# A change to a kernel

A Trainium2 kernel in raw Bass. Each change is traced through the code before it is run; then its result is given, and at the end why.

## The inputs

From the reference program:

~~~python
D_MODEL = 1024
BATCH = 1
SEQ = 1024
DEPTH = 1
DEC_BATCH = 8
DEC_SEQ = 4
PAST_LEN = 512
PAGE_SIZE = 128
N_BRANCH = 4
BRANCH_W = D_MODEL // 4
H_A = 4
HD_A = BRANCH_W // H_A
Q_BLOCK = 128
SB_BIAS_INIT = -8.0
H_B = 4
DK_B = BRANCH_W // H_B
DV_B = BRANCH_W // H_B
CHUNK_B = 64
W_C = BRANCH_W
H_C = 4
CONV_C = 4
RG_C = 8.0
W_D = BRANCH_W
POOL_WINDOWS = (2, 4, 8, 16)
POOL_G = len(POOL_WINDOWS)
POOL_HIST = max(POOL_WINDOWS) - 1
D_FF = 2816
CONV_F = 3
D_PLE = 256
EPS = 1e-6
IN_SIZES = (BRANCH_W,) * 10 + (N_BRANCH * D_MODEL,)
F32 = jnp.float32
kernel_name = 'hybrid_sb_hgrn2_rglru_pool_decoder_step'
~~~

The reference program's inputs, by name, type and shape:

~~~text
x_prompt: float32 [1, 1024, 1024]
x_sample: float32 [8, 4, 1024]
cache_k: float32 [1, 40, 128, 4, 64]
cache_v: float32 [1, 40, 128, 4, 64]
state_hgrn: float32 [1, 8, 4, 64, 64]
state_rglru_h: float32 [1, 8, 256]
state_rglru_conv: float32 [1, 8, 3, 256]
state_pool: float32 [1, 8, 15, 256]
state_ffn_conv: float32 [1, 8, 2, 5632]
page_table: int32 [8, 4]
p_prompt: float32 [1, 1, 1024, 256]
p_sample: float32 [1, 8, 4, 256]
norm_mix: float32 [1, 1024]
w_in: float32 [1, 1024, 6656]
q_norm: float32 [1, 64]
k_norm: float32 [1, 64]
sb_bias: float32 [1, 4]
lb_logits: float32 [1, 256]
hgrn_norm: float32 [1, 64]
conv_c_w: float32 [1, 4, 256]
conv_c_b: float32 [1, 256]
w_rg_a: float32 [1, 4, 64, 64]
b_rg_a: float32 [1, 256]
w_rg_x: float32 [1, 4, 64, 64]
b_rg_x: float32 [1, 256]
lam: float32 [1, 256]
w_pool: float32 [1, 4, 64, 64]
pool_scale: float32 [1, 256]
w_branch: float32 [1, 4, 256, 1024]
w_out: float32 [1, 1024, 1024]
norm_ffn: float32 [1, 1024]
w_up: float32 [1, 1024, 5632]
conv_f_w: float32 [1, 3, 5632]
conv_f_b: float32 [1, 5632]
w_down: float32 [1, 2816, 1024]
norm_ple: float32 [1, 1024]
w_ple_gate: float32 [1, 1024, 1024]
w_ple: float32 [1, 256, 1024]
~~~

## The kernel

This version passes the check below. Parts that the changes do not touch are left out, as marked.

~~~python
from contextlib import ExitStack
import numpy as np
import concourse.bass as bass
from concourse import mybir
F32 = mybir.dt.float32
F32R = mybir.dt.float32r
I32 = mybir.dt.int32
ALU = mybir.AluOpType
ACT = mybir.ActivationFunctionType
ds = bass.ds
P = 128
D = 1024
SEQ = 1024
DB, DL = 8, 4
NS = DB * DL
T = SEQ + NS
KD = D // P
# ... lines 18 to 21 left out
PAST = PAGES * P
# ... lines 23 to 27 left out
CH = 128
NCH = SEQ // CH
# ... lines 30 to 33 left out
XD, GC, GB, QA = range(8, 16, 2)
# ... lines 35 to 45 left out
LEVELS = (64, 32, 16, 8, 4, 2, 1)
NL = len(LEVELS) + 1
# ... lines 48 to 53 left out
PAR, NPAR = table(("norm_mix", KD), ("norm_ffn", KD), ("norm_ple", KD), ("conv_c_w", 8), ("conv_c_b", 2),
                  ("b_rg_a", 2), ("b_rg_x", 2), ("lam", 2), ("pool_scale", 2), ("q_norm", 1), ("k_norm", 1),
# ... lines 56 to 72 left out
SPLITS = ZB + FILLS
MLO, ULO = SPLITS, SPLITS + 4 * LATE
PLACES = (("states0", 2), ("levels0", 8), ("out0", 3), ("start1", 4), ("states1", 2), ("levels1", 8), ("out1", 2),
          ("norms", 6), ("steps", 13))
# ... lines 77 to 87 stand in the diff
def item_of(n):
    return n if n < SAMPLE_ITEM else n + 1
TURNS = [0]
for s_ in range(ITEMS):
# ... lines 92 to 94 left out
def parts(place):
    first = 0
    for name, n in PLACES:
        if name == place:
            return range(first, first + n)
        first += n
    assert False, place
assert sum(n for _, n in PLACES) == 3 * FILLS
USERS = ("XC0", "XC1", "XD0", "XD1", "GC0", "GC1", "C00", "C01", "FB0", "FB1", "D0", "D1", "QB0", "QB1", "C10", "C11",
         "IB0", "IB1", "GB0", "GB1", "VA0", "VA1")
RING = ("XD0", "XD1", "GC0", "GC1", "FB0", "FB1", "QB0", "QB1", "IB0", "IB1", "GB0", "GB1", "VA0", "VA1")
# ... lines 106 to 133 left out
def program(nc, a, o):
    with ExitStack() as ctx:
# ... lines 136 to 138 left out
        def S(name):
            if name not in sems:
                sems[name] = ctx.enter_context(nc.semaphore(name))
            return sems[name]
# ... lines 143 to 147 left out
        small = sb("small", [P, 96])
# ... lines 149 to 151 left out
        BIG = sb("BIG", [P, 16 * T + NR])
# ... lines 153 to 155 left out
        Z = BIG[:, 0:16 * T].rearrange("p (c t) -> p c t", c=16)
        R0 = 16 * T
        ps = [ctx.enter_context(nc.psum_tensor(f"ps{s}", [P, 1536], F32)) for s in range(2)]
        pst = [ctx.enter_context(nc.psum_tensor(f"pst{s}", [P, 512], F32)) for s in range(2)]
# ... lines 160 to 165 left out
        def pc(name, j=0, n=1):
            return par[:, PAR[name] + j:PAR[name] + j + n]
# ... lines 168 to 186 left out
        xs = Region().take(KD, T)
# ... lines 188 to 190 left out
        SS, SQ, RS = Z[:, XD + 1, :], Z[:, GC:GC + 2, :], Z[:, QA, :]
# ... lines 192 to 206 left out
        FB = r.take(2, T)
        QB = r.take(2, T)
        XC = FB
# ... lines 210 to 213 left out
        Sall = r.take(NCH, P)
# ... lines 215 to 218 left out
        KF, QF = Z[:, GC:GC + 2, :], Z[:, QA:QA + 2, :]
# ... lines 220 to 244 left out
        MIX = r.take(KD, T)
# ... lines 246 to 256 left out
        ACC = Region(r.at - R0 + 4 * KD * P).take(T)
        Hh, Hl = rounded("Hh", -8 * T, KD, T), rounded("Hl", 0, KD, T)
# ... lines 259 to 290 left out
        def slab(s):
            return ps[s].rearrange("p (g t) -> p g t", g=3)[:, :, 0:SPAN]
        def spans(x):
            return (x.rearrange("p o (g t) -> p (o g) t", g=3) if len(x.shape) == 3 else
                    x.rearrange("p (g t) -> p g t", g=3))
# ... lines 296 to 303 left out
        def _(sp):
# ... lines 305 to 309 left out
            for k in range(KD):
                if k < len(ZW_PIECES):
                    z_weights(k)
                sp.dma_start(xs[:, k, :], a["x"][k]).then_inc(S(f"x_in{X_SEMS[k]}"), 16)
# ... lines 314 to 330 left out
            def out(name, src, idx=None):
                nonlocal outs
                dst = o[name] if idx is None else o[name][idx]
                sp.dma_start(dst, src).then_inc(S("stored"), 16)
                outs += 16
            def z_wait(user):
                sp.wait_ge(S(f"z_free{USERS.index(user) % 2}"), USERS.index(user) // 2 + 1)
            sp.wait_ge(S("xc_done"), 2)
# ... lines 339 to 341 left out
            sp.wait_ge(S("xc_done"), 4)
# ... lines 343 to 352 left out
            sp.dma_start(spill[0], Z[:, XD:XD + 2, :]).then_inc(S("d_rows"), 16)
            sp.wait_ge(S("c_scanned"), 2)
            sp.wait_ge(S("c_out"), 2)
            sp.dma_start(spill[1], Z[:, GC:GC + 2, :]).then_inc(S("c_rows"), 16)
# ... lines 357 to 377 left out
            sp.dma_start(Z[:, KA:KA + 2, :], gates[0:2].rearrange("n p t -> p n t")).then_inc(S("zk_in0"), 16)
            sp.dma_start(Z[:, QA:QA + 2, :], gates[2:4].rearrange("n p t -> p n t")).then_inc(S("zk_in1"), 16)
            sp.wait_ge(S("pt_in"), 16)
            def page_in(n):
                src, dst = ("ck", kp) if n < DB else ("cv", vp)
# ... lines 383 to 415 left out
            sp.dma_start(Z[:, XD:XD + 2, :], spill[0]).then_inc(S("d_rows"), 16)
            sp.wait_ge(S("page_used"), 2 * DB)
            sp.dma_start(Z[:, GC:GC + 2, :], spill[1]).then_inc(S("c_rows"), 16)
# ... lines 419 to 505 left out
        def _(pe):
# ... lines 507 to 517 left out
            def fill(p, halves=(0, 1)):
                u, part = divmod(p, 3)
                if 0 in halves:
                    if part == 0:
                        pe.wait_ge(S("w_lo"), ZB + u + 1)
                    if fill_before(p):
                        pe.wait_ge(S("gate_out"), fill_before(p))
# ... lines 525 to 549 left out
            for k in range(KD):
                if k in (0, 2, 4):
                    pe.wait_ge(S("zw_lo"), k // 2 + 1)
                pe.wait_ge(S("h_hi"), k + 1)
# ... lines 554 to 558 left out
                pe.wait_ge(S("h_lo"), k + 1)
# ... lines 560 to 573 left out
            def slot_of(user):
                n = USERS.index(user)
                pe.wait_ge(S(f"z_free{n % 2}"), n // 2)
                return n % 2
            def block_z(user):
                r = RING.index(user)
                pe.wait_ge(S("w_lo"), r + 1)
                w = (gate_u[:, 0], gate_u[:, 1]) if user == "GC0" else (Uh[:, r % 2], Ul[:, r % 2])
                dense3(slot_of(user), w, (chunks(Hh), chunks(Hl)), KD, ("h_lo", KD) if user == "GC0" else None)\
                    .then_inc(S("z_done"), 1)
            def unit(user, w, x, ready):
                pe.wait_ge(S("cd_ready"), ready)
                whole(slot_of(user), w, x).then_inc(S("cd_done"), 1)
            def turned_v(n, x):
                for g in range(3):
                    m = 3 * n + g
                    if m >= 2:
                        pe.wait_ge(S("vt_free"), m - 1)
                    for c in range(4 * g, min(4 * g + 4, NCH + 1)):
                        w = P if c < NCH else NS
                        ins = nc.tensor.transpose(pst[m % 2][0:w, (c % 4) * P:(c % 4) * P + P], x[:, c * P:c * P + w],
# ... lines 595 to 601 stand in the diff
                        slot_of(("XD0", "XD1")[s])
                        pe.wait_ge(S("w_lo"), s + 1)
                    for w, x in ((Uh, Hh), (Uh, Hl), (Ul, Hh)):
                        for g, (t0, n) in enumerate(SPANS):
                            ins = nc.tensor.matmul(psb(3 * s + g), w[:, s, k], x[:, k, t0:t0 + n],
                                                   start=(k == 0 and w is Uh and x is Hh),
                                                   stop=(k == KD - 1 and w is Ul))
                    if k == KD - 1:
                        ins.then_inc(S("z_done"), 1)
# ... lines 611 to 618 left out
            block_z("FB1")
            for i in range(2):
                unit(f"D{i}", wpool[:, i], Z[:, XD + i], 3 + i)
# ... lines 622 to 627 left out
            pe.wait_ge(S("z_free0"), USERS.index("IB0") // 2 + 1)
            turned_v(0, turn[:, 0])
            block_z("GB0")
            pe.wait_ge(S("z_free1"), USERS.index("IB1") // 2 + 1)
# ... lines 632 to 635 left out
            for i in range(2):
                pe.wait_ge(S(f"z_free{i}"), USERS.index(f"VA{i}") // 2 + 1)
                turned_v(2 + i, turn[:, i])
            pe.wait_ge(S("vt_free"), 12)
            for i in range(2):
# ... lines 641 to 696 left out
                pe.wait_ge(S("b_afree"), 4 * NL * (i + 1))
# ... lines 698 to 719 left out
                pe.wait_ge(S("gate_out"), parts(f"out{i}")[-1] + 1)
# ... lines 721 to 725 left out
            for j in range(4):
                if j == 0:
                    pe.wait_ge(S("gate_out"), parts("norms")[-2] + 1)
# ... lines 729 to 761 left out
            def transposes(s):
# ... lines 763 to 765 left out
                for g in range(TURNS[s], TURNS[s + 1]):
                    if g >= 2:
                        pe.wait_ge(S("a_tfree"), g - 1)
                    elif g == 0:
                        pe.wait_ge(S("gate_out"), parts("norms")[-1] + 1)
# ... lines 771 to 792 left out
            def filler_free(s):
                done = [f for f in FILL_STEPS if f < s]
                if done:
                    pe.wait_ge(S("gate_out"), parts("steps")[len(done) - 1] + 1)
# ... lines 797 to 1035 left out
        def _(act):
            link = Link(act, S("act_chain"))
            def rstd(src, dst):
                link(nc.scalar.activation(spans(dst), src, ACT.Ln, bias=epsc))
                return nc.scalar.activation(dst, dst, ACT.Exp, scale=-0.5)
            epsc = small[:, 90:91]
            def z_high(p):
                k0, k1 = ZW_PIECES[p]
                act.wait_ge(S(("zk_in0", "zk_in1", "zw_in")[p]), 16)
                nc.scalar.activation(zh[:, :, k0:k1], zw[:, :, k0:k1], ACT.Copy).then_inc(S("zw_hi"), 1)
            act.preload_act_table_set("natural_log_exp_and_others")
            act.wait_ge(S("lam_steps"), 1)
            act.wait_ge(S("params_in"), 16)
            for k in range(KD):
# ... lines 1050 to 1052 left out
                nc.scalar.activation(Hh[:, k], xs[:, k, :], ACT.Copy, scale=pc("norm_mix", k)).then_inc(S("h_hi"), 1)
                if k >= 2:
                    act.wait_ge(S("n1_ss"), k - 1)
                nc.scalar.activation(SQ[:, k % 2], xs[:, k, :], ACT.Square).then_inc(S("n1_sq"), 1)
# ... lines 1057 to 1069 stand in the diff
                    act.wait_ge(S("zc_done"), 3 + k)
# ... lines 1071 to 1080 stand in the diff
                if i:
                    act.wait_ge(S("c_scanned"), i)
                for g, (dst, bias) in enumerate(((cR, "b_rg_a"), (cI, "b_rg_x"))):
                    act.wait_ge(S("cd_done"), (1, 5)[i] + g)
                    nc.scalar.activation(spans(dst), slab(g), ACT.Sigmoid, bias=pc(bias, i)).then_inc(S(f"z_free{g}"), 1)
                for g in range(2):
                    z_wait(f"C{i}{g}")
            def decay(i):
                link(nc.scalar.activation(cA, cR, ACT.Exp, scale=small[:, 20 + i:21 + i]))
                nc.scalar.activation(cB, cA, ACT.Square).then_inc(S("c_a"), 1)
                nc.scalar.activation(cR, cR, ACT.Tanh, scale=small[:, 22 + i:23 + i]).then_inc(S("c_a"), 1)
# ... lines 1092 to 1094 left out
            def gelu(i):
                z_wait(f"GC{i}")
                nc.scalar.activation(Z[:, GC + i, :], Z[:, GC + i, :], ACT.Gelu_apprx_tanh).then_inc(S("c_gelu"), 1)
            def turned_v(n):
                for g in range(3):
                    m = 3 * n + g
                    act.wait_ge(S("vt_done"), m + 1)
                    j, t0, nt, w = (n + 2) % 4, 4 * g, (4, 4, 1)[g], (P, P, NS)[g]
                    nc.scalar.activation(VT[0:w, t0:t0 + nt, j * P:j * P + P],
# ... lines 1104 to 1119 stand in the diff
                nc.scalar.activation(spans(Z[:, XD + i, :]), slab(i), ACT.Copy, scale=pc("pool_scale", i))\
                    .then_inc(S(f"z_free{i}"), 1)
            for i in range(2):
                z_out(f"QB{i}", QB[:, i])
            rates(1)
            decay(1)
            z_out("IB0", turn[:, 0])
            root(1)
            gelu(1)
            z_out("IB1", turn[:, 1])
            act.wait_ge(S("pool_read"), 2)
            turned_v(0)
            z_out("GB0", Z[:, GB, :])
            turned_v(1)
            z_out("GB1", Z[:, GB + 1, :])
            def gate_out(p):
                act.wait_ge(S("gate_done"), p + 1)
                if p >= 2:
                    act.wait_ge(S(f"gate_stored{p % 2}"), 16 * (p // 2))
                nc.scalar.activation(gstage[:, p % 2], psb(fill_bank(p)), ACT.Copy).then_inc(S("gate_out"), 1)
                act.wait_ge(S("gate_out"), p + 1)
                act.dma_start(gates[p // 3, :, (p % 3) * PART:(p % 3) * PART + PART], gstage[:, p % 2])\
                    .then_inc(S(f"gate_stored{p % 2}"), 16)
            def before(i):
                f, q, g = FB[:, i], QB[:, i], Z[:, GB + i, :]
                if i == 0:
                    act.wait_ge(S("d_rows"), 16)
                    for user in ("FB0", "QB0", "GB0"):
                        z_wait(user)
                    for user in ("FB1", "QB1", "GB1"):
                        z_wait(user)
# ... lines 1151 to 1159 left out
                nc.scalar.activation(f, f, ACT.Sigmoid, scale=-1.0).then_inc(S("b_acts"), 1)
# ... lines 1161 to 1165 left out
                nc.scalar.activation(bE, b, ACT.Exp).then_inc(S("b_acts"), 1)
                nc.scalar.activation(bdec[:, 0:8], b[:, CH - 1:SEQ:CH], ACT.Exp).then_inc(S("b_acts"), 1)
                nc.scalar.activation(bdec[:, 8:16], b[:, SEQ + DL - 1:T:DL], ACT.Exp).then_inc(S("b_acts"), 1)
                act.wait_ge(S("b_pre"), 7 * i + 5)
                nc.scalar.activation(bE, bd_, ACT.Exp, scale=-1.0).then_inc(S("b_acts"), 1)
                if i:
                    for p in parts("start1")[2:]:
                        gate_out(p)
            for i in range(2):
                before(i)
                if i == 0:
                    for j in range(2):
                        z_out(f"VA{j}", turn[:, j])
                    for j in range(2):
                        turned_v(2 + j)
                    act.wait_ge(S("c_rows"), 16)
                for g in range(3):
                    act.wait_ge(S("b_tdone"), 3 * i + g + 1)
                    w = min(4, NCH + 1 - 4 * g) * P
# ... lines 1185 to 1193 stand in the diff
                    if l == 0:
                        act.wait_ge(S("b_u"), i + 1)
                    dv = bd_[:, 0:nt].rearrange("p (n h m) -> p n h m", h=2, m=m)
                    kv = KF[:, l % 2, 0:nt].rearrange("p (n h m) -> p n h m", h=2, m=m)
# ... lines 1198 to 1205 stand in the diff
                act.wait_ge(S("b_factors"), 7 * (i + 1))
                nc.scalar.activation(bE[:, 0:SEQ], ps[0][:, 0:SEQ], ACT.Square).then_inc(S("b_osq"), 1)
                nc.scalar.activation(bE[:, SEQ:T], pst[1][:, 0:NS], ACT.Square).then_inc(S("b_osq"), 1)
                for p in parts(f"out{i}"):
                    gate_out(p)
                act.wait_ge(S("b_ms"), i + 1)
                rstd(slab(1), bE).then_inc(S("b_rs"), 1)
            def a_rs(j):
# ... lines 1214 to 1216 left out
                rstd(slab(j % 2), nrs[j % 2]).then_inc(S("a_rs"), 1)
            order = (KA, KA + 1, QA, QA + 1)
            for p in parts("norms")[:-1]:
                gate_out(p)
            act.wait_ge(S("b_over"), 2)
            for j in range(4):
# ... lines 1223 to 1225 left out
                nc.scalar.activation(nsq[j % 2], Z[:, order[j], :], ACT.Square).then_inc(S("a_sq"), 1)
# ... lines 1227 to 1230 left out
            nc.scalar.activation(spans(nrs[1]), slab(1), ACT.Ln, bias=epsc).then_inc(S("a_ln"), 1)
            act.wait_ge(S("a_ln"), 1)
            nc.scalar.activation(nrs[1], nrs[1], ACT.Exp, scale=-0.5).then_inc(S("a_rs"), 1)
# ... lines 1234 to 1253 left out
            def turned(s):
                n = head_of(s)
                for g in range(TURNS[s], TURNS[s + 1]):
                    j0 = 4 * (g - TURNS[s])
                    act.wait_ge(S("a_tdone"), g + 1)
                    if n is None:
                        dst, src = (wTs, pst[g % 2][:, 0:PAST]) if j0 == 0 else (wTn, pst[g % 2][0:NS, 0:P])
                    else:
# ... lines 1262 to 1264 left out
                        dst, src = wT[n % 3][:, j0 * P:j0 * P + w], pst[g % 2][:, 0:w]
                    nc.scalar.activation(dst, src, ACT.Copy).then_inc(S("a_tfree"), 1)
            for s in range(ITEMS + 3):
# ... lines 1268 to 1273 left out
                if s - 2 == SCORES_AT[0]:
                    act.wait_ge(S("as_sc"), 1)
                    nc.scalar.activation(sc[:, 0:PAST], ps[1][:, 1024:1024 + PAST], ACT.Copy).then_inc(S("as_out"), 1)
# ... lines 1277 to 1285 left out
            def late_high(i, v):
                act.wait_ge(S(f"uw_in{v % 2}"), i * (16 * LATES[v % 2]) + 16 * (v // 2 + 2))
                nc.scalar.activation(Uh[:, v % 2], uraw[:, v % 2], ACT.Copy).then_inc(S("late_hi"), 1)
            def branch_high(i, q):
                act.wait_ge(S("mw_in"), i * 32 + (16 * q + 16))
                wait_prior(act, S("m_proj"), i * 8 - 4 if q == 0 else i * 8)
                nc.scalar.activation(mwh[:, q], mwb, ACT.Copy).then_inc(S("mw_hi"), 1)
            def row_high(u):
# ... lines 1294 to 1298 left out
                for r_ in range(2):
                    nc.scalar.activation(Bh[:, 2 * n + r_], Z[:, BRANCH_AT[n] + r_, :], ACT.Copy).then_inc(S("b_hi"), 1)
# ... lines 1301 to 1326 left out
            def tile_high(r, half):
                act.wait_ge(S(f"uw_in{half}"), r * 16 + 16 * (4 * LATES[half] + 2))
                nc.scalar.activation(Uh[:, half], uraw[:, half], ACT.Copy).then_inc(S("late_hi"), 1)
            for k in range(KD):
# ... lines 1331 to 1336 left out
                nc.scalar.activation(Hh[:, k], mixed(k), ACT.Copy).then_inc(S("mix_hi"), 1)
            def spread(c, scale, done):
# ... lines 1339 to 1341 left out
                nc.scalar.activation(nh(c), raw[:, c], ACT.Copy).then_inc(S("n_hi"), 1)
# ... lines 1343 to 1357 left out
            nc.scalar.activation(nRS, nRS, ACT.Exp, scale=-0.5).then_inc(S("norm_rs"), 1)
            act.wait_ge(S("tables_in"), 64)
            def u_round(i, last=False):
# ... lines 1361 to 1363 left out
                for q in range(2):
                    for half in range(2):
# ... lines 1366 to 1377 left out
                        nc.scalar.activation(fo[:, :, 0:2], src[:, SEQ - 2:SEQ].rearrange("p (o e) -> p o e", o=1),
                                             ACT.Copy).then_inc(S(f"u_read{half}"), 1)
# ... lines 1380 to 1385 left out
                        if q == 1 and half == 0:
# ... lines 1387 to 1391 left out
                            else:
                                wait_prior(act, S("d_done"), i * PIECES)
                                nc.scalar.activation(Dh, draw, ACT.Copy).then_inc(S("d_hi"), 1)
# ... lines 1395 to 1410 left out
            nc.scalar.activation(Dh[:, :, FIRST_D:KD], draw[:, :, FIRST_D:KD], ACT.Copy).then_inc(S("d_hi"), 1)
# ... lines 1412 to 1419 left out
            for q in range(2):
                nc.scalar.activation(Dh[:, :, q:q + 1], draw[:, :, q:q + 1], ACT.Copy).then_inc(S("d_hi"), 1)
            act.wait_ge(S("pe_in"), 16)
            nc.scalar.activation(Gh, V, ACT.Copy).then_inc(S("mix_hi"), 1)
# ... lines 1424 to 1427 left out
            nc.scalar.activation(nRS, nRS, ACT.Exp, scale=-0.5).then_inc(S("norm_rs"), 1)
            def p_round(i, last=False):
                for q in range(2):
                    act.wait_ge(S("p_gate"), i * 2 + (q + 1))
                    if not last:
                        act.wait_ge(S(f"uw_in{q}"), i * 16 + 16 * (4 * LATES[q] + PLE + 3))
                        nc.scalar.activation(Uh[:, q], uraw[:, q], ACT.Copy).then_inc(S("late_hi"), 1)
                    act.wait_ge(S("p_gfree"), i * 2 + (q + 1))
                    nc.scalar.activation(sigp[:, q], sigp[:, q], ACT.Sigmoid).then_inc(S("p_sig"), 1)
                    if not last:
                        act.wait_ge(S(f"u_done{q}"), i + (PLE + 1))
                        src = draw[:, :, q + 2:q + 3] if isinstance(i, int) else draw[:, :, ds(i * 2 + (q + 2), 1)]
                        nc.scalar.activation(Dh[:, :, q:q + 1], src, ACT.Copy).then_inc(S("d_hi"), 1)
            rounds(act, 3, p_round)
            p_round(3, True)
        @block.vector
        def _(dve):
            v = nc.vector
# ... lines 1446 to 1451 stand in the diff
                v.tensor_tensor(zl[:, :, k0:k1], zw[:, :, k0:k1], zh[:, :, k0:k1].bitcast(F32), ALU.subtract)\
                    .then_inc(S("zw_lo"), 1)
            def x_low(k):
                dve.wait_ge(S("h_hi"), k + 1)
                v.scalar_tensor_tensor(Hl[:, k], xs[:, k, :], pc("norm_mix", k), Hh[:, k].bitcast(F32), ALU.mult,
                                       ALU.subtract).then_inc(S("h_lo"), 1)
            def sum_square(k):
# ... lines 1459 to 1461 left out
                else:
                    dve.wait_ge(S("n1_ss"), k)
                    v.tensor_tensor(SS, SS, SQ[:, k % 2], ALU.add).then_inc(S("n1_ss"), 1)
            for k in range(KD):
                if k < len(ZW_PIECES):
                    z_low(k)
                x_low(k)
# ... lines 1469 to 1492 stand in the diff
            link(v.reciprocal(p_, p_))
            link(v.tensor_tensor(s_, e_, p_, ALU.mult))
            link(v.tensor_tensor(s2, s_, s_, ALU.mult))
            link(v.tensor_scalar(p_, s2, 1.0 / 17, None, ALU.mult))
            for n in range(7, 0, -1):
                link(v.scalar_tensor_tensor(p_, p_, 1.0 / (2 * n + 1), s2, ALU.add, ALU.mult))
            link(v.tensor_scalar(p_, p_, 1.0, 2.0, ALU.add, ALU.mult))
            link(v.tensor_tensor(p_, p_, s_, ALU.mult))
            link(v.tensor_tensor(p_, p_, small[:, 0:2], ALU.add))
# ... lines 1502 to 1507 stand in the diff
                x, y = XC[:, i], cX[:, i]
                w = [pc("conv_c_w", 2 * j + i) for j in range(4)]
                link(v.tensor_copy(cext[:, :, 0:3], chist[:, i]),
                     v.tensor_copy(cext[:, :, 3:7], x[:, SEQ:T].rearrange("p (b t) -> p b t", b=DB)))
                ys = y[:, SEQ:T].rearrange("p (b t) -> p b t", b=DB)
                link(v.tensor_scalar(y[:, 0:SEQ], x[:, 0:SEQ], w[3], pc("conv_c_b", i), ALU.mult, ALU.add),
                     v.tensor_scalar(ys, cext[:, :, 3:7], w[3], pc("conv_c_b", i), ALU.mult, ALU.add))
                for j in (2, 1, 0):
                    d = 3 - j
# ... lines 1517 to 1525 stand in the diff
                dEs = dE[:, HIST + SEQ:EXT].rearrange("p (b t) -> p b t", b=DB)
                if i == 0:
                    dve.wait_ge(S("h_lo"), 2 * KD)
# ... lines 1529 to 1532 left out
                src, dst = dE, dF
                for w in ((1, 2), (1, 2, 4, 8))[i]:
                    top = w == (2, 8)[i]
                    if top:
                        link(v.tensor_tensor(dst[HD:P, 2 * w - 1:EXT], src[HD:P, 2 * w - 1:EXT],
                                             src[HD:P, w - 1:EXT - w], ALU.add),
                             v.tensor_copy(dst[0:HD, HIST:EXT], src[0:HD, HIST:EXT]))
                    else:
                        link(v.tensor_tensor(dst[:, 2 * w - 1:EXT], src[:, 2 * w - 1:EXT], src[:, w - 1:EXT - w],
                                             ALU.add))
                    src, dst = dst, src
# ... lines 1544 to 1551 left out
                dve.sem_inc(S("cd_ready"), 1)
                dve.sem_inc(S("pool_read"), 1)
            for i in range(2):
                dve.wait_ge(S("c_a"), 2 * i + 2)
                v.scalar_tensor_tensor(cB, cB, 1.0, cR, ALU.add, ALU.mult).then_inc(S("c_1ma2"), 1)
# ... lines 1557 to 1567 left out
                v.tensor_tensor(Z[:, GC + i, :], Z[:, GC + i, :], cX[:, i], ALU.mult).then_inc(S("c_out"), 1)
# ... lines 1569 to 1573 left out
            for i in range(2):
# ... lines 1575 to 1580 left out
                v.tensor_tensor_scan(b, rmask, b, 0.0, ALU.mult, ALU.add).then_inc(S("b_pre"), 1)
# ... lines 1582 to 1592 left out
                link(v.tensor_tensor(dp, bp, bp[:, :, CH - 1:CH].to_broadcast([P, NCH, CH]), ALU.subtract),
                     v.tensor_tensor(dss, bs, bs[:, :, DL - 1:DL].to_broadcast([P, DB, DL]), ALU.subtract))
# ... lines 1595 to 1598 left out
                for bb in range(DB):
                    ins = v.tensor_scalar(vbd[0:NS, bb, :], VT[0:NS, NCH, HW + i * P:HW + i * P + P],
# ... lines 1601 to 1607 left out
                dve.wait_ge(S("vt_free"), 12)
                UBp = QF[:, 1, 0:NCH * P].rearrange("p (c m) -> p c m", c=NCH)
                bdb = cc("bd").rearrange("p (o m) -> p o m", o=1).to_broadcast([P, NCH, P])
                up = ps[0][:, 0:SEQ].rearrange("p (c m) -> p c m", c=NCH)
# ... lines 1612 to 1623 stand in the diff
                    for bb in range(DB):
                        v.scalar_tensor_tensor(vbd[:, bb, :], S0[:, bb, :], bdec[:, 8 + bb:9 + bb], vbd[:, bb, :],
                                               ALU.mult, ALU.add).then_inc(S("b_states"), 1)
                def differences(l, m):
                    if l:
                        dve.wait_ge(S("b_exps"), 2 * (len(LEVELS) * i + l))
                    nt = T if m <= 2 else SEQ
                    bv = b[:, 0:nt].rearrange("p (n w) -> p n w", w=2 * m)
                    dv = bd_[:, 0:nt].rearrange("p (n w) -> p n w", w=2 * m)
                    if l >= 2:
                        dve.wait_ge(S("b_adone"), 4 * (NL * i + l - 1))
                    if l >= 7:
                        dve.wait_ge(S("b_sdone"), 6 * i + 2 * (l - 6))
                    v.tensor_tensor(dv, bv, bv[:, :, m - 1:m].to_broadcast([P, nt // (2 * m), 2 * m]), ALU.subtract)\
                        .then_inc(S("b_diff"), 1)
                def factors(l, m):
                    nt = T if m <= 2 else SEQ
                    dve.wait_ge(S("b_exps"), 2 * (len(LEVELS) * i + l + 1))
                    if l == 0:
                        dve.wait_ge(S("vt_free"), 12)
                    def halves(x):
                        return x[:, 0:nt].rearrange("p (n h m) -> p n h m", h=2, m=m)
                    kv = halves(KF[:, l % 2])[:, :, 0, :]
                    link(v.tensor_tensor(kv, kv, halves(kk)[:, :, 0, :], ALU.mult),
                         v.tensor_tensor(halves(QF[:, l % 2])[:, :, 1, :], halves(qq)[:, :, 1, :],
                                         halves(bE)[:, :, 1, :], ALU.mult))
                    dve.sem_inc(S("b_factors"), 1)
                def select(l):
                    n = NL * i + l
                    for g in range(4):
                        cg, hh = divmod(g, 2)
                        dve.wait_ge(S("b_adone"), 4 * n + g + 1)
                        bank = ps[hh][:, cg * 512:cg * 512 + 512].rearrange("p (c m) -> p c m", c=4)
                        v.copy_predicated(att[:, 4 * cg:4 * cg + 4, hh, :],
                                          masks[:, l:l + 1, :].to_broadcast([P, 4, P]), bank).then_inc(S("b_afree"), 1)
                    if l >= 5:
                        for hh in range(2):
# ... lines 1661 to 1673 stand in the diff
                dve.wait_ge(S("b_odone"), i + 1)
                dve.wait_ge(S("b_osq"), 2 * i + 2)
                link(v.tensor_tensor(gg[:, 0:SEQ], gg[:, 0:SEQ], ps[0][:, 0:SEQ], ALU.mult),
                     v.tensor_tensor(gg[:, SEQ:T], gg[:, SEQ:T], pst[1][:, 0:NS], ALU.mult))
                dve.wait_ge(S("b_rs"), i + 1)
                dve.wait_ge(S("states_stored"), i + 1)
                link(v.scalar_tensor_tensor(gg, gg, pc("hgrn_norm"), bE, ALU.mult, ALU.mult))
# ... lines 1681 to 1686 left out
            for j in range(4):
                dve.wait_ge(S("a_rs"), j + 1)
                if j < 2:
                    link(v.scalar_tensor_tensor(Z[:, KA + j, :], Z[:, KA + j, :], pc("k_norm"), rs[j % 2], ALU.mult,
                                                ALU.mult))
                else:
                    link(v.scalar_tensor_tensor(Z[:, QA + j - 2, :], Z[:, QA + j - 2, :], pc("q_norm"), rs[j % 2],
# ... lines 1694 to 1749 left out
            def mixed_low(k):
                dve.wait_ge(S("mix_hi"), k + 1)
                v.tensor_tensor(Ml[:, k], mixed(k), Hh[:, k].bitcast(F32), ALU.subtract).then_inc(S("mix_lo"), 1)
            def row_low(u):
                n = TURN_OF[u]
                for r_ in range(2):
                    dve.wait_ge(S("b_hi"), 2 * u + r_ + 1)
                    v.tensor_tensor(Bl[:, BRANCH_AT[n] - 8 + r_], Z[:, BRANCH_AT[n] + r_, :],
                                    Bh[:, 2 * n + r_].bitcast(F32), ALU.subtract).then_inc(S("b_lo"), 1)
            def m_round(i, last=False):
# ... lines 1760 to 1763 left out
                for u in range(8):
# ... lines 1765 to 1779 left out
                    else:
                        dst = ACC if n < 3 else MIX[:, KD - 1] if last and u == 7 else sig
                        v.tensor_tensor(dst, ACC, sig, ALU.add).then_inc(S("m_added"), 1)
# ... lines 1783 to 1789 left out
            def low(c, done):
                dve.wait_ge(S("n_hi"), done + c + 1)
                v.tensor_tensor(Fl[:, c], raw[:, c], nh(c).bitcast(F32), ALU.subtract).then_inc(S("n2_h"), 1)
            for c in range(KD):
# ... lines 1794 to 1796 left out
                v.tensor_tensor(spans(X[:, c]), spans(X[:, c]), slab(q), ALU.add).then_inc(S("r_added"), 1)
                low(c, 0)
                if c < KD - 1:
# ... lines 1800 to 1802 left out
                    else:
                        dve.wait_ge(S("r_ss"), c)
                        v.tensor_tensor(nSS, nSS, nSQ, ALU.add).then_inc(S("r_ss"), 1)
            def add_down(n):
                x = X[:, n // 3, (n % 3) * SPAN:(n % 3) * SPAN + SPAN]
                v.tensor_tensor(x, x, psb(DOWN_BANKS[n % 8]), ALU.add).then_inc(S("d_added"), 1)
            dve.wait_ge(S("tables_in"), 64)
            def u_round(i):
                first, last = isinstance(i, int) and i == 0, isinstance(i, int) and i == 10
                for q in range(2):
# ... lines 1813 to 1823 left out
                    for half in range(2):
# ... lines 1825 to 1827 left out
                        elif half == 0:
                            dve.wait_ge(S("norm_rs"), 2)
# ... lines 1830 to 1836 left out
                        ys, xs = y[:, SEQ:T].rearrange("p (b t) -> p b t", b=DB), x[:, SEQ:T].rearrange("p (b t) -> p b t", b=DB)
# ... lines 1838 to 1865 left out
            def square_sum(d):
# ... lines 1867 to 1869 left out
                else:
                    dve.wait_ge(S("r_ss"), KD - 1 + d)
                    v.tensor_tensor(dSS, dSS, dSQ, ALU.add).then_inc(S("r_ss"), 1)
# ... lines 1873 to 1881 left out
            def p_round(i):
                for q in range(2):
                    c = i * 2 + q
                    if isinstance(i, int) and q == 0:
                        dve.wait_ge(S("g_ready"), NF)
                        dve.wait_ge(S("norm_rs"), 3)
                    dve.wait_ge(S("p_gate"), i * 2 + (q + 1))
                    v.tensor_tensor(spans(sigp[:, q]), slab(0), spans(nRS), ALU.mult).then_inc(S("p_gfree"), 1)
                    dve.wait_ge(S("p_sig"), i * 2 + (q + 1))
                    dve.wait_ge(S(f"u_done{q}"), i + (PLE + 1))
                    v.tensor_tensor(spans(sigp[:, q]), spans(sigp[:, q]), slab(1), ALU.mult).then_inc(S("p_efree"), 1)
# ... lines 1893 to 1895 left out
                    v.tensor_tensor(yout[:, q:q + 1, :], x, sigp[:, q:q + 1, :], ALU.add).then_inc(S("y_ready"), 1)
            rounds(dve, 4, p_round)
        @block.gpsimd
        def _(pool):
            def split(r_):
# ... lines 1901 to 1907 left out
                elif r_ > 2:
                    if r_ - 2 < ZB:
                        pool.wait_ge(S("z_done"), r_ - 1)
# ... lines 1911 to 1936 left out
            def branch_low(i, q):
                pool.wait_ge(S("mw_hi"), i * 2 + (q + 1))
                nc.gpsimd.tensor_tensor(mwl[:, q], mwb, mwh[:, q].bitcast(F32), ALU.subtract).then_inc(S("mw_lo"), 1)
# ... lines 1940 to 1956 left out
            def o_low(i):
                for half in range(2):
                    tile_low(i, half)
                    if isinstance(i, int) and half == 0:
                        pool.wait_ge(S("mix_hi"), MIX_POOL + 1)
                        nc.gpsimd.tensor_tensor(Ml[:, MIX_POOL], MIX[:, MIX_POOL], Hh[:, MIX_POOL].bitcast(F32),
                                                ALU.subtract).then_inc(S("mix_lo4"), 1)
            rounds(pool, UP + 1, o_low)
            def w_round(i, last=False):
# ... lines 1966 to 1970 left out
                if last:
                    nc.gpsimd.tensor_tensor(Dl[:, :, 0:FIRST_D], draw[:, :, 0:FIRST_D],
                                            Dh[:, :, 0:FIRST_D].bitcast(F32), ALU.subtract).then_inc(S("d_lo"), 1)
                    pool.wait_ge(S("split_hi"), NF - 1)
                    nc.gpsimd.tensor_tensor(Gl[:, 0], dSQ, Gh[:, 0].bitcast(F32), ALU.subtract).then_inc(S("d_lo"), 1)
# ... lines 1976 to 1979 left out
                else:
                    nc.gpsimd.tensor_tensor(Dl, draw, Dh.bitcast(F32), ALU.subtract).then_inc(S("d_lo"), 1)
# ... lines 1982 to 1985 left out
            def p_low(i):
# ... lines 1987 to 1992 left out
                if isinstance(i, int):
                    pool.wait_ge(S("mix_hi"), KD + 1)
                    nc.gpsimd.tensor_tensor(Gl, V, Gh.bitcast(F32), ALU.subtract).then_inc(S("g_ready"), 1)
            def y_round(i):
                for q in range(2):
                    pool.wait_ge(S("y_ready"), i * 2 + (q + 1))
                    dst = (o["y"][i * 2 + q] if isinstance(i, int) else
                           o["y"][ds(i * 2 + q, 1)].rearrange("o p t -> (o p) t"))
                    pool.dma_start(dst, yout[:, q]).then_inc(S(f"y_out{q}"), 16)
# ... lines 2002 to 2125 left out
~~~

## The check

Each version is built for the chip and then run in the instruction-level simulator with its race detector on. The run must end, and the outputs must be finite and agree with the reference within bounds. A version can fail by a data race, a semaphore race, a deadlock, NaN or inf, wrong values, a read of memory that it has not written, or a refusal by the build. The simulator fills memory that was never written with NaN and refuses most reads of bytes that still belong to an earlier tile.

## Change 1, to the kernel above

~~~diff
--- before.py
+++ after.py
@@ -77,11 +77,11 @@
 TWO_BANKS = 34
 SAMPLE_ITEM = 20
 ITEMS = 4 * NCH + 1
-SCORES_AT = (4, 10)
-NEW_AFTER = 4
+SCORES_AT = (4, 12)
+NEW_AFTER = 6
 VALUES_AT = (26, 32)
 SHORT = 8
-FILL_STEPS = {s: j for j, s in enumerate((0, 2, 6, 8, 12, 14, 16, 18, 20, 22, 24, 28, 30))}
+FILL_STEPS = {s: j for j, s in enumerate((0, 2, 6, 8, 10, 14, 16, 18, 20, 22, 24, 28, 30))}
 PV_ORDER = (0, 2, 4, 6, 1, 3, 5, 7)
 def head_of(s):
     return s if s < SAMPLE_ITEM else None if s == SAMPLE_ITEM else s - 1
@@ -595,7 +595,7 @@
                                                   cc("ident"))
                     ins.then_inc(S("vt_done"), 1)
             for k in range(KD):
-                if k == 2:
+                if k == 1:
                     mean_square()
                 for s in range(2):
                     if k == 0:
@@ -1057,13 +1057,17 @@
             for i in range(2):
                 act.wait_ge(S("zc_done"), 1 + i)
                 nc.scalar.activation(spans(XC[:, i]), slab(i), ACT.Copy).then_inc(S(f"z_free{i}"), 1)
+            act.wait_ge(S("lam_steps"), 2)
+            nc.scalar.activation(small[:, 4:6], small[:, 2:4], ACT.Exp, scale=-1.0).then_inc(S("c_exp"), 1)
             for g, (t0, n) in enumerate(SPANS):
                 act.wait_ge(S("norm_sum"), g + 1)
                 nc.scalar.activation(RS[:, t0:t0 + n], pst[g % 2][:, 0:n], ACT.Ln, bias=epsc).then_inc(S("n1_ln"), 1)
             act.wait_ge(S("n1_ln"), 3)
             nc.scalar.activation(RS, RS, ACT.Exp, scale=-0.5).then_inc(S("norm_rs"), 1)
-            act.wait_ge(S("lam_steps"), 2)
-            nc.scalar.activation(small[:, 4:6], small[:, 2:4], ACT.Exp, scale=-1.0).then_inc(S("c_exp"), 1)
+            def z_out(user, dst):
+                act.wait_ge(S("z_done"), RING.index(user) + 1)
+                nc.scalar.activation(spans(dst), slab(USERS.index(user) % 2), ACT.Copy)\
+                    .then_inc(S(f"z_free{USERS.index(user) % 2}"), 1)
             for k in range(KD):
                 act.wait_ge(S("h_n"), k + 1)
                 if k < KD - 1:
@@ -1071,10 +1075,8 @@
                 else:
                     act.wait_ge(S("z_done"), 2)
                 nc.scalar.activation(Hh[:, k], xs[:, k, :], ACT.Copy).then_inc(S("h_hi"), 1)
-            def z_out(user, dst):
-                act.wait_ge(S("z_done"), RING.index(user) + 1)
-                nc.scalar.activation(spans(dst), slab(USERS.index(user) % 2), ACT.Copy)\
-                    .then_inc(S(f"z_free{USERS.index(user) % 2}"), 1)
+                if 5 <= k < 7:
+                    z_out(f"XD{k - 5}", Z[:, XD + k - 5, :])
             def z_wait(user):
                 act.wait_ge(S(f"z_free{USERS.index(user) % 2}"), USERS.index(user) // 2 + 1)
             def rates(i):
@@ -1104,16 +1106,15 @@
                                          pst[m % 2][0:w, 0:nt * P].rearrange("p (c m) -> p c m", c=nt), ACT.Copy)\
                         .then_inc(S("vt_free"), 1)
             for i in range(2):
-                z_out(f"XD{i}", Z[:, XD + i, :])
-            for i in range(2):
                 z_out(f"GC{i}", Z[:, GC + i, :])
             act.wait_ge(S("lam_steps"), 3)
             rates(0)
             decay(0)
             act.wait_ge(S("raw_stored"), 1)
             z_out("FB0", FB[:, 0])
+            act.wait_ge(S("cd_ready"), 2)
+            z_out("FB1", FB[:, 1])
             root(0)
-            z_out("FB1", FB[:, 1])
             gelu(0)
             for i in range(2):
                 act.wait_ge(S("cd_done"), 3 + i)
@@ -1185,9 +1186,7 @@
                     m = P if g < 2 else NS
                     nc.scalar.activation(kdt[0:m, 4 * g:4 * g + w // P, :].rearrange("p c m -> p (c m)"),
                                          pst[(3 * i + g) % 2][0:m, 0:w], ACT.Copy).then_inc(S("b_tfree"), 1)
-                for p in parts(f"states{i}"):
-                    gate_out(p)
-                for l, m in enumerate(LEVELS):
+                def exponents(l, m):
                     n = len(LEVELS) * i + l
                     nt = T if m <= 2 else SEQ
                     act.wait_ge(S("b_diff"), n + 1)
@@ -1198,8 +1197,12 @@
                     ev = bE[:, 0:nt].rearrange("p (n h m) -> p n h m", h=2, m=m)
                     nc.scalar.activation(kv[:, :, 0, :], dv[:, :, 0, :], ACT.Exp, scale=-1.0).then_inc(S("b_exps"), 1)
                     nc.scalar.activation(ev[:, :, 1, :], dv[:, :, 1, :], ACT.Exp).then_inc(S("b_exps"), 1)
-                    if l:
-                        gate_out(parts(f"levels{i}")[l - 1])
+                exponents(0, LEVELS[0])
+                for p in parts(f"states{i}"):
+                    gate_out(p)
+                for l, m in enumerate(LEVELS[1:]):
+                    exponents(l + 1, m)
+                    gate_out(parts(f"levels{i}")[l])
                 for p in parts(f"levels{i}")[NL - 2:]:
                     gate_out(p)
                 act.wait_ge(S("b_odone"), i + 1)
@@ -1446,6 +1449,9 @@
             link = Link(dve, S("dve_chain"))
             v.memset(small[:, 90:91], EPS).then_inc(S("lam_steps"), 1)
             dve.wait_ge(S("params_in"), 16)
+            link(v.tensor_scalar(small[:, 0:2], pc("lam", 0, 2), -1.0, 0.0, ALU.mult, ALU.max))
+            v.scalar_tensor_tensor(small[:, 2:4], small[:, 0:2], 2.0, pc("lam", 0, 2), ALU.mult, ALU.add)\
+                .then_inc(S("lam_steps"), 1)
             def z_low(p):
                 k0, k1 = ZW_PIECES[p]
                 dve.wait_ge(S("zw_hi"), p + 1)
@@ -1469,24 +1475,6 @@
                 if k:
                     sum_square(k - 1)
             sum_square(KD - 1)
-            link(v.tensor_scalar(small[:, 0:2], pc("lam", 0, 2), -1.0, 0.0, ALU.mult, ALU.max))
-            v.scalar_tensor_tensor(small[:, 2:4], small[:, 0:2], 2.0, pc("lam", 0, 2), ALU.mult, ALU.add)\
-                .then_inc(S("lam_steps"), 1)
-            dve.wait_ge(S("norm_rs"), 1)
-            def h_norm(k):
-                v.scalar_tensor_tensor(xs[:, k, :], xs[:, k, :], pc("norm_mix", k), RS, ALU.mult, ALU.mult)\
-                    .then_inc(S("h_n"), 1)
-            def h_low(k):
-                dve.wait_ge(S("h_hi"), KD + k + 1)
-                v.tensor_tensor(Hl[:, k], xs[:, k, :], Hh[:, k].bitcast(F32), ALU.subtract).then_inc(S("h_lo"), 1)
-            h_norm(0)
-            for k in range(KD):
-                if k < KD - 1:
-                    h_norm(k + 1)
-                h_low(k)
-            for i in range(2):
-                dve.wait_ge(S(f"z_free{i}"), 1)
-                v.tensor_tensor(XC[:, i], XC[:, i], RS, ALU.mult).then_inc(S("xc_done"), 1)
             dve.wait_ge(S("c_exp"), 1)
             e_, s_, s2, p_ = small[:, 4:6], small[:, 6:8], small[:, 8:10], small[:, 10:12]
             link(v.tensor_scalar(p_, e_, 2.0, None, ALU.add))
@@ -1502,6 +1490,24 @@
             link(v.tensor_scalar(small[:, 20:22], p_, -8.0, None, ALU.mult),
                  v.tensor_scalar(small[:, 22:24], p_, 8.0, None, ALU.mult))
             dve.sem_inc(S("lam_steps"), 1)
+            dve.wait_ge(S("norm_rs"), 1)
+            for i in range(2):
+                dve.wait_ge(S(f"z_free{i}"), 1)
+                v.tensor_tensor(XC[:, i], XC[:, i], RS, ALU.mult).then_inc(S("xc_done"), 1)
+            def h_norm(k):
+                v.scalar_tensor_tensor(xs[:, k, :], xs[:, k, :], pc("norm_mix", k), RS, ALU.mult, ALU.mult)\
+                    .then_inc(S("h_n"), 1)
+            def h_low(k):
+                dve.wait_ge(S("h_hi"), KD + k + 1)
+                v.tensor_tensor(Hl[:, k], xs[:, k, :], Hh[:, k].bitcast(F32), ALU.subtract).then_inc(S("h_lo"), 1)
+            h_norm(0)
+            for k in range(KD):
+                if k < KD - 1:
+                    h_norm(k + 1)
+                h_low(k)
+            for i in range(2):
+                dve.wait_ge(S(f"z_free{i}"), USERS.index(f"XD{i}") // 2 + 1)
+                v.tensor_tensor(Z[:, XD + i, :], Z[:, XD + i, :], RS, ALU.mult).then_inc(S("xc_done"), 1)
             dve.wait_ge(S("cd_in"), 96)
             for i in range(2):
                 dve.wait_ge(S("xc_done"), i + 1)
@@ -1517,9 +1523,6 @@
                     link(v.scalar_tensor_tensor(y[:, d:SEQ], x[:, 0:SEQ - d], w[j], y[:, d:SEQ], ALU.mult, ALU.add),
                          v.scalar_tensor_tensor(ys, cext[:, :, j:j + 4], w[j], ys, ALU.mult, ALU.add))
                 dve.sem_inc(S("cd_ready"), 1)
-            for i in range(2):
-                dve.wait_ge(S(f"z_free{i}"), USERS.index(f"XD{i}") // 2 + 1)
-                v.tensor_tensor(Z[:, XD + i, :], Z[:, XD + i, :], RS, ALU.mult).then_inc(S("xc_done"), 1)
             for i in range(2):
                 dve.wait_ge(S("xc_done"), 3 + i)
                 x = Z[:, XD + i, :]
@@ -1612,12 +1615,11 @@
                 us_ = ps[1][:, 0:SEQ].rearrange("p (c m) -> p c m", c=NCH)
                 v.tensor_tensor(UBp, up, bdb, ALU.mult).then_inc(S("b_ufree"), 1)
                 v.tensor_tensor(vbd, us_, bdb, ALU.mult).then_inc(S("b_ufree"), 1)
-                def prompt_states():
+                def prompt_states(cs):
                     dve.wait_ge(S("b_ufree"), 2 * i + 1)
-                    link(v.tensor_copy(Sall[:, 0, :], UBp[:, 0, :]))
-                    for c in range(1, NCH):
+                    for c in cs:
                         link(v.scalar_tensor_tensor(Sall[:, c, :], Sall[:, c - 1, :], bdec[:, c:c + 1], UBp[:, c, :],
-                                                    ALU.mult, ALU.add))
+                                                    ALU.mult, ALU.add) if c else v.tensor_copy(Sall[:, 0, :], UBp[:, 0, :]))
                 def sample_states():
                     dve.wait_ge(S("b_ufree"), 2 * i + 2)
                     dve.wait_ge(S("s0_in"), 16 * (i + 1))
@@ -1661,13 +1663,17 @@
                             dve.wait_ge(S("b_sdone"), 6 * i + 2 * (l - 5) + hh + 1)
                             v.copy_predicated(atts[0:NS, hh, :], smasks[:, l - 5, :], pst[hh][0:NS, 0:NS])\
                                 .then_inc(S("b_sfree"), 1)
-                for l in range(NL + 1):
+                differences(0, LEVELS[0])
+                prompt_states(range(3))
+                factors(0, LEVELS[0])
+                differences(1, LEVELS[1])
+                prompt_states(range(3, NCH))
+                select(0)
+                factors(1, LEVELS[1])
+                for l in range(2, NL + 1):
                     if l < NL - 1:
                         differences(l, LEVELS[l])
-                    if l >= 1:
-                        select(l - 1)
-                    else:
-                        prompt_states()
+                    select(l - 1)
                     if l < NL - 1:
                         factors(l, LEVELS[l])
                 sample_states()
~~~

### Trace

1. Hunks in order.
 - Constants: `SCORES_AT` (4,12), `NEW_AFTER` 6, fill step 12 becomes 10.
 - PE: `mean_square()` runs at k=1 (pst banks, SS).
 - ACT: the `small[:, 4:6]` Exp moves ahead of the norm Ln; `z_out` is defined earlier.
 - ACT: `z_out` of XD0/XD1 moves into the Hh loop at k=5 and 6 (ps0, ps1, Z[8], Z[9]).
 - ACT: FB1 is evacuated before `root(0)`, behind a new `cd_ready` 2 wait.
 - ACT: `exponents(0)` precedes the states `gate_out`s.
 - DVE: the first lam steps move up; the lam chain, XC scaling and XD scaling are reordered.
 - DVE: `prompt_states` is split into chunks 0..2 and 3..7 around `factors(0)`.

2. Constants. The old fill steps are the even numbers up to 30 except 4, 10 and 26; those three are `SCORES_AT` and `VALUES_AT[0]`. The new set is the even numbers except 4, 12 and 26. The count stays 13, matching `("steps", 13)`, so a fill and a score step still do not share a number. `filler_free` counts `f < s` over the ascending dict, so its list remains ordered. The users of `NEW_AFTER` and of the second score step are left out and remain unjudged.

3. `mean_square` at k=1. Does it need something later than k=1? Its result reaches ACT through `norm_sum`, and ACT answers with `n1_ln`. Before the Ln, ACT now also waits on `lam_steps` 2. SS comes from `sum_square(KD - 1)`, which DVE issues without needing `norm_rs`. The body and its waits are left out. The XD accumulation lies in ps banks, while the norm sums are read from `pst[g % 2]`, so the open groups are not in the same banks. ACT cannot block PE's third sum: of the sums, its Ln for g=0 needs only `norm_sum` 1, and the `zc_done` and `lam_steps` waits ahead of it need none.

4. Lam steps. DVE: memset gives `lam_steps` 1, `params_in` is waited for, a linked op writes `small[:, 0:2]`, and the next gives `lam_steps` 2. `link` is built one line before its first use. ACT waits `lam_steps` 1 near its start and 2 before the Exp; the Exp reads `small[:, 2:4]`. DVE waits `c_exp` 1 after `sum_square(7)`. A cycle? ACT reaches the Exp after `zc_done` 1 and 2, and the XC matmuls use `h_hi` and `h_lo` up to 8, all issued by DVE before its `c_exp` wait. So no cycle. `lam_steps` 3 still follows the linked chain, and `rates(0)` still waits for it.

5. XD evacuation in the loop. At k=0 ACT waits `h_n` 1 and `zc_done` 3; at k=5 it writes Hh[5], then `z_out("XD0")` waits `z_done` 1; at k=6 it waits `z_done` 2; at k=7 its own `z_done` 2 is already met. Does PE need ACT to finish XD? The XD matmuls read the old Hh and Hl of x, and slices are replaced only after `zc_done` 3+k. PE's k=7 thus needs no copy of the loop; in particular slice 7 is replaced only after `z_done` 2. No circular wait appears.

6. `z_out("XD1")` writes Z[9], which is SS. Can a reader remain? SS is read by the mean-square matmuls, and ACT waited `norm_sum` 1, 2, 3 before the loop, so those reads are complete. XD0 goes to Z[8]; RS is Z[14] and SQ is Z[10:12]. PE may still be writing ps1 while ACT reads ps0: different banks. GC0 cannot take ps0 early, because `slot_of` for index 4 requires `z_free0` 2, which the XD0 copy itself supplies.

7. DVE scaling order. XC: `norm_rs` 1 and `z_free{i}` 1 precede the multiplication, which gives `xc_done` 1, 2. XD: `z_free{i}` at 2//2+1 = 2, which is the XD copy; then `xc_done` 3, 4. The conv waits `xc_done` i+1 and the pool waits 3+i, so values and increments match, in the same order as before. The sync queue's waits at 2 and 4 still mean that XC and XD are scaled.

8. Does moving XC earlier lose protection for what lies under `cX`? The old `xc_done` came after the `h_low`s; the new 1 and 2 do not. The last `h_low(7)` is followed on DVE by two XD multiplications, then by linked copies to `cext` before the first write of y. The Trainium skill states VectorE is a strict FIFO, and a held link comes between. The ACT reads of xs are behind `h_hi` 16, which `h_low(7)` waited for. The pool keeps its own `h_lo` 16 wait. RS has the XD scaling as its last printed reader, and that now comes earlier.

9. FB1 before `root(0)`. FB overlays XC, so FB1 overwrites XC[1], which conv 1 reads. Which line orders that? `act.wait_ge(S("cd_ready"), 2)`: conv increments follow `link`, and the pool's increments come later, so value 2 means conv 1 is done. `raw_stored` is waited before FB0, as before; its increment is left out. Deadlock? FB1 needs `z_done` 6; PE's FB1 needs `z_free1` 4, given by the C01 sigmoid in `rates(0)`. Conv 1 waits on nothing from `root`. PE issues FB1 before D0, so D0's later `cd_ready` 3 is no obstacle.

10. `exponents(0)` first. It waits `b_diff` 7i+1 and `b_u` i+1, then writes half of the `SEQ` columns of KF[0] and of bE. DVE issues `differences(0)` before the split states and needs nothing from the states `gate_out`s in printed lines. Could PE need those `gate_out`s before `b_u`? `fill_before` and the fill positions are left out; the `gstage` pair and the start1 outputs made before this point give no printed sign of a cycle. For i=0 the old GC rows are safe by `c_rows` 16; for i=1, select(7) of the first half has consumed every attention bank. Levels: `enumerate(LEVELS[1:])` gives exponents 1..6 with level parts 0..5, identical to the old l-1.

11. Split states. UBp lives in QF[:, 1]. Could `factors` overwrite it? `factors(0)` writes index 0; `factors(1)` writes index 1, but comes after `prompt_states(range(3, NCH))`, whose ops are linked. Chunk 0 is the copy, 1 and 2 scan; the second call starts at 3 reading Sall[2]. `differences(1)` waits `b_exps` 2(7i+1), and exponents(0) supplies it. The later loop gives select(1)..select(7), factors 2..6, differences 2..6: same counts. A reader of Sall keyed to `b_factors` 7i+1 would see less than before; such a reader would have to be in left-out lines, though the printed output stage waits `b_afree` 32(i+1).

12. Weighing. The printed counts all agree and no cycle was found. The riskiest new access is FB1 over XC[1], closed by the `cd_ready` 2 wait; next comes XD1 over SS, closed by `norm_sum` 3. The unseen users of `NEW_AFTER` and the PE fill order leave some doubt. The forecast is that the version passes.

Verdict before the run: it passes the check (chance of passing: 83 in 100).

### Result

The version passed the check. It also gave the right result on a Trainium2 chip.

## Why change 1 passed

A near version failed with a data race:

~~~text
RaceCondition: Single-core race (core 0)
WRITE(BIG) without proper synchronization with prior op READ(BIG) which is DVE instruction #71, but this WRITE is only synchronized with DVE instructions through #69.
Prior Instruction I-11164 : DVE TensorCopy out=[dt.float32@BIG_set+40163:[[40328, 128], [7, 8], [1, 4]]] in=[dt.float32@BIG_set+30848:[[40328, 128], [1, 32]]]  update:S[dve_chain]++1
Current Instruction I-9667 : ACT Activation wait:S[z_done]>=6 out=[dt.float32@BIG_set+29824:[[40328, 128], [1, 1056]]] in=[dt.float32@ps1_set:[[1536, 128], [512, 3], [1, 352]], 0, 1, 0] func=ActivationFunctionType.Copy  update:S[z_free1]++1
~~~

From that version to this one:

~~~diff
--- before.py
+++ after.py
@@ -1113,4 +1113,5 @@
             act.wait_ge(S("raw_stored"), 1)
             z_out("FB0", FB[:, 0])
+            act.wait_ge(S("cd_ready"), 2)
             z_out("FB1", FB[:, 1])
             root(0)
~~~

The change most easily breaks where FB1 moves ahead of `root(0)`. `XC = FB`, so `z_out("FB1", FB[:, 1])` overwrites `XC[:, 1]`, which conv 1 reads on the Vector engine. `act.wait_ge(S("cd_ready"), 2)` keeps it right: each conv ends with one `dve.sem_inc(S("cd_ready"), 1)` after its linked reads of `x`, so 2 means conv 1 is done. The pool's increments come later on the same engine.

The near version lacks only that line. Its message names ACT `I-9667`, wait `z_done` >= 6, writing 1056 elements from 29824, against DVE `I-11164`, reading 32 from 30848. The distance is 1024, `SEQ`: likely conv 1's `v.tensor_copy(cext[:, :, 3:7], x[:, SEQ:T]...)`. The write was ordered only through DVE #69; the read is #71.

`z_done` 6 says the PE has filled PSUM; it does not say that the Vector engine has read the old rows. The rule comes from the message and the code; the skill's overview agrees that engines run in parallel and synchronize only through semaphores.

Before the change `root(0)` stood ahead of FB1. Its body is left out; likely it waits `c_1ma2`, which the Vector engine raises after both convs. The near version on a chip: not run.

The trace in hindsight. The forecast was right. Step 9 decided it: it found FB1 over `XC[:, 1]`, named `cd_ready` 2 as the order, and showed no cycle, with `z_done` 6 and `z_free1` 4; both recount correctly (5+1 and 9//2). Step 4 has two false details, neither of which changes its conclusion. `link` is built three lines before its first use, not one. `h_hi` is raised by ACT in its first loop, ahead of the Exp, so only the `h_lo` increments are issued by DVE.

Step 8 rested on the unprinted layout of `cX` and on `Link`; step 10 on the left-out `fill_before` and PE fill positions; step 11 left readers of `Sall` open; steps 2 and 12 left `NEW_AFTER` open. The pass settles that none of these failed the check in this version. Step 9 did not say what had ordered FB1 before the change, likely the `raw_stored` wait (sync raised it after `xc_done` 4, which then came behind both convs) and its place after `root(0)`.

To carry over. When a PSUM evacuation moves earlier and its SBUF destination aliases a buffer another engine still reads, look for a wait on that reader's completion; the wait on the matmul that fills the PSUM does not supply it unless the PE's waits before the matmul already covered that reader, directly or through another engine that had waited for it.
